# Gated attention and pooling branches, output projection, residual and final normalisation

A Trainium2 kernel in Tile, and a series of changes to it. Each change is traced through the code, then its result is given.

The front part normalises and transposes the rows, projects them slab by slab with operands split into a high and a low F32R part, and runs the attention and pooling branches from generators that `run` interleaves. The branch results go to DRAM tiles such as `aT_d` and `bT_d`, and the merge gates to `sm_d`. The closing part multiplies the results by the branch and output weights with a seven-product block scheme, whose weight forms are built step by step through the two `wraw` slots and whose partial sums sit in four `kept` slots. Under `tc.manual_schedule` the tensor, vector, scalar and sync engines keep the order of the code, and semaphores follow from the tracked accesses. A last loop over eight row pairs forms the output product, adds the residual in `xts`, and scales the rows by the reciprocal of their root mean square.

## The inputs

The reference program's inputs, by name, type and shape:

~~~text
x_prompt: float32 [1, 2048, 1024]
x_sample: float32 [1, 64, 1024]
cache_k: float32 [1, 1, 4096, 8, 128]
cache_v: float32 [1, 1, 4096, 8, 128]
state_pool: float32 [1, 1, 15, 1024]
norm_g: float32 [1, 1024]
w_in: float32 [1, 1024, 8192]
w_pool: float32 [1, 4, 256, 256]
pool_scale: float32 [1, 1024]
w_br_a: float32 [1, 1024, 1024]
w_br_b: float32 [1, 1024, 1024]
w_out: float32 [1, 1024, 1024]
final_g: float32 [1024]
~~~

## The kernel

This version passes the check below. Parts that the changes do not touch are left out, as marked.

~~~python
from contextlib import ExitStack
import concourse.bass as bass
import concourse.tile as tile
from concourse import bass_utils, mybir
from concourse.masks import make_identity
from concourse._compat import with_exitstack
F32 = mybir.dt.float32
F32R = mybir.dt.float32r
AF = mybir.ActivationFunctionType
ALU = mybir.AluOpType
PSUM = bass.MemoryType.PSUM
DRAM = bass.MemoryType.DRAM
P = 128
D = 1024
KT = D // P
H = 8
DH = 128
SEQ = 2048
DEC = 64
PAST = 4096
RA = SEQ // 2 + DEC
RB = SEQ // 2
R = SEQ + DEC
WINDOWS = (2, 4, 8, 16)
BUF = 15
EPS = 1e-6
SCALE = DH ** -0.5
NEG = -1e30
OFF_Q, OFF_K, OFF_V, OFF_GA, OFF_U, OFF_GB, OFF_M = (i * 1024 for i in range(7))
GROUPS_A = ((0, 512), (512, 256), (768, 320))
GROUPS_B = ((0, 512), (512, 512))
FINE_A = ((0, 256), (256, 256), (512, 256), (768, 320))
FINE_B = ((0, 256), (256, 256), (512, 256), (768, 256))
NR = 352
WFORMS = ("b11", "b21", "t2", "t1", "t3", "b22", "t4")
# ... lines 36 to 42 left out
):
# ... lines 44 to 50 left out
    dram = ctx.enter_context(tc.tile_pool(name="dram", bufs=1, space=DRAM))
    aT_d = dram.tile([D, R], F32, name="aT_d")
    bT_d = dram.tile([D, R], F32, name="bT_d")
    gb_d = dram.tile([D, R], F32, name="gb_d")
    sm_d = dram.tile([2 * D, R], F32, name="sm_d")
    mp_d = dram.tile([D, R], F32, name="mp_d")
    m_d = dram.tile([D, R], F32, name="m_d")
    tw_d = dram.tile([3, 4, D // 2, D // 2], F32, name="tw_d")
    const = ctx.enter_context(tc.tile_pool(name="const", bufs=1))
    ident = const.tile([P, P], F32, name="ident")
    make_identity(nc, ident)
    identr = const.tile([P, P], F32R, name="identr")
    rstd = const.tile([P, 17], F32, name="rstd")
    def split(hi, lo, src, eng=None):
        if eng == "v":
            nc.vector.tensor_copy(hi, src)
        else:
            nc.scalar.copy(hi, src)
        (nc.gpsimd if eng == "g" else nc.vector).tensor_tensor(lo, src, hi.bitcast(F32), op=ALU.subtract)
    def rsqrt_of_mean(out, ss, tmp):
        v = tmp[0]
        nc.vector.tensor_scalar(v, ss, 1.0 / D, EPS, op0=ALU.mult, op1=ALU.add)
        nc.scalar.activation(tmp[1], v, AF.Sqrt)
        nc.vector.reciprocal(out, tmp[1])
        nc.vector.tensor_tensor(tmp[1], out, out, op=ALU.mult)
        nc.vector.tensor_tensor(tmp[1], tmp[1], v, op=ALU.mult)
        nc.vector.tensor_scalar(tmp[1], tmp[1], -0.5, 1.5, op0=ALU.mult, op1=ALU.add)
        nc.vector.tensor_tensor(out, out, tmp[1], op=ALU.mult)
    def row_tile(half, i):
        if half == 0 and i == 8:
            return xs, DEC
        r0 = half * 1024 + i * P
        return xp[r0:r0 + P], P
    clock = [0.0]
    waiting = []
    def mm_ns(n):
        return max(107.0, n * 0.4167)
    def defer(delay, fn):
        waiting.append((clock[0] + delay, fn))
    def settle(final=False):
        for w in [w for w in waiting if final or w[0] <= clock[0]]:
            waiting.remove(w)
            clock[0] += w[1]() or 0.0
    def run(*gens):
        gens = [[g, t, 0.0] for g, t in gens if g is not None]
        while gens:
            g = min(gens, key=lambda x: x[2] / x[1])
            try:
                ns = next(g[0])
                g[2] += ns
                clock[0] += ns
            except StopIteration:
                gens.remove(g)
            settle()
    def chain(*gs):
        for g in gs:
            yield from g
    def take(gen, ns):
        t = 0.0
        while t < ns:
            try:
                d = next(gen)
            except StopIteration:
                return
            t += d
            yield d
    with ExitStack() as front:
        pool = front.enter_context(tc.tile_pool(name="front", bufs=1, side="left"))
        psum = front.enter_context(tc.tile_pool(name="fpsum", bufs=2, space=PSUM))
        sidex = ExitStack()
        side = sidex.enter_context(tc.tile_pool(name="side", bufs=1, side="right"))
        attx = ExitStack()
        attp = attx.enter_context(tc.tile_pool(name="attp", bufs=1, side="right"))
        def stage(name):
            return side.tile([P, 528], F32, name=name, tag="st", bufs=4)
        def outgoing(name):
            return pool.tile([P, 512], F32, name=name, tag="out", bufs=3)
        mask2 = side.tile([P, DEC], F32R, name="mask2")
        ident2 = side.tile([P, DEC], F32, name="ident2")
        pscale = side.tile([P, KT], F32, name="pscale")
        icnt = side.tile([P, 16], F32, name="icnt")
        hist = side.tile([P, KT, BUF], F32, name="hist")
        shist = side.tile([P, KT, BUF], F32, name="shist")
        ss = pool.tile([P, 17], F32, name="ss")
        sq = [pool.tile([P, 17], F32, name=f"sq{i}") for i in range(2)]
        nc.vector.memset(ss, 1.0)
        nc.scalar.activation(sq[0], ss, AF.Sqrt)
        hhi = pool.tile([P, KT, RA], F32R, name="hhi")
        hlo = pool.tile([P, KT, RA], F32R, name="hlo")
        def square_sum(c, b, m, xt):
            jk = attp.tile([P, 528], F32, name="jk", tag="be", bufs=8)
            acc = pool.tile([P, 1], F32, name="acc", tag="acc", bufs=4)
            nc.scalar.activation(jk[0:m, 0:512], xt[0:m, 0:512], AF.Square,
                                 accum_out=ss[0:m, c:c + 1] if b == 0 else acc[0:m])
            if b == 1:
                nc.vector.tensor_tensor(ss[0:m, c:c + 1], ss[0:m, c:c + 1], acc[0:m], op=ALU.add)
        def root(c0, n):
            rsqrt_of_mean(rstd[:, c0:c0 + n], ss[:, c0:c0 + n], [t[:, c0:c0 + n] for t in sq])
        def load_x(half, i, b, t):
            src, m = row_tile(half, i)
            nc.sync.dma_start(t[0:m, 0:512], src[:, b * 512:(b + 1) * 512])
            return m
        def norm_gain():
            g = []
            for b in range(2):
                g.append(attp.tile([P, 528], F32, name="g_bc", tag="be", bufs=8))
                nc.sync.dma_start(g[b][:, 0:512], norm_g[0:1, b * 512:(b + 1) * 512].broadcast_to([P, 512]))
            return g
        def normalise(half, i, b, m, xt, gain):
            c = half * 9 + i
            x = xt[0:m, 0:512]
            if b and c > 1:
                nc.vector.tensor_scalar(x, x, rstd[0:m, c:c + 1], None, op0=ALU.mult)
                nc.gpsimd.tensor_tensor(x, x, gain[b][0:m, 0:512], op=ALU.mult)
            else:
                nc.vector.scalar_tensor_tensor(x, x, rstd[0:m, c:c + 1], gain[b][0:m, 0:512],
                                               op0=ALU.mult, op1=ALU.mult)
        def transposed_h(i, b, m, xt):
            tr = psum.tile([P, 512], F32, name="tr")
            trv = tr.rearrange("p (j r) -> p j r", j=4)
            for j in range(4):
                nc.tensor.transpose(trv[:, j, 0:m], xt[0:m, j * P:(j + 1) * P], ident[0:m, 0:m])
            split(hhi[:, b * 4:b * 4 + 4, i * P:i * P + m], hlo[:, b * 4:b * 4 + 4, i * P:i * P + m],
                  trv[:, :, 0:m])
            return 436.0
        x0 = {}
        gain0 = []
        def prepare_x0(i0, i1):
            for i in range(i0, i1):
                m = DEC if i == 8 else P
                if 4 <= i < 8:
                    both = attp.tile([P, 2, 512], F32, name="xt2", tag="v", bufs=4)
                for b in range(2):
                    if i < 4:
                        xt = attp.tile([P, 512], F32, name="xt", tag=("khi", "klo")[b], bufs=4)
# ... lines 186 to 198 left out
        def build_h0(i0, i1):
            for i in range(i0, i1):
                for b in range(2):
                    yield transposed_h(i, b, DEC if i == 8 else P, x0[i, b])
        def stats1():
            for i in range(8):
                for b in range(2):
                    xt = stage("xs")
                    load_x(1, i, b, xt)
                    square_sum(9 + i, b, P, xt)
                yield 1.0
            root(9, 8)
        def build_h1(i0, i1):
            gain = norm_gain()
            for i in range(i0, i1):
                for b in range(2):
                    xt = attp.tile([P, 528], F32, name="xb", tag="be", bufs=8)
                    load_x(1, i, b, xt)
                    normalise(1, i, b, P, xt, gain)
                    yield transposed_h(i, b, P, xt)
        def load_w(src, kts, width, eng=None):
            whi = pool.tile([P, kts, width], F32R, name="whi", tag="whi", bufs=2)
            wlo = pool.tile([P, kts, width], F32R, name="wlo", tag="wlo", bufs=2)
            sv = src.rearrange("(k p) c -> p k c", p=P)
            step = 512 // width
            for k in range(0, kts, step):
                raw = pool.tile([P, step, width], F32, name="raw", tag="raw", bufs=3)
# ... lines 226 to 228 left out
        def proj(groups, slabs, eng=None):
            ws = [load_w(win[:, col:col + P], KT, P, eng) for col, _ in slabs]
            for g, (c0, n) in enumerate(groups):
                for (whi, wlo), (_, evac) in zip(ws, slabs):
                    ps = psum.tile([P, 512], F32, name="pj")
                    for k in range(KT):
                        nc.tensor.matmul(ps[:, 0:n], whi[:, k], hhi[:, k, c0:c0 + n], start=k == 0, stop=False)
                        nc.tensor.matmul(ps[:, 0:n], whi[:, k], hlo[:, k, c0:c0 + n], start=False, stop=False)
                        nc.tensor.matmul(ps[:, 0:n], wlo[:, k], hhi[:, k, c0:c0 + n], start=False, stop=k == KT - 1)
                        if k == KT - 1:
                            evac(g, c0, n, ps)
                        if k % 2:
                            yield 6 * mm_ns(n)
        def groups_of(half):
            return GROUPS_A if half == 0 else GROUPS_B
        def slab_ns(half):
            return 24 * sum(mm_ns(n) for _, n in groups_of(half))
        def gate_evac(half, dst, row, silu):
            def evac(g, c0, n, ps):
                s = outgoing("sgm")
                nc.scalar.activation(s[:, 0:n], ps[:, 0:n], AF.Sigmoid)
                if silu:
                    nc.vector.tensor_tensor(s[:, 0:n], ps[:, 0:n], s[:, 0:n], op=ALU.mult)
                r0 = half * RA + c0
                nc.sync.dma_start(dst[row:row + P, r0:r0 + n], s[:, 0:n])
            return evac
        def merge_gate(half, c):
            return (OFF_M + c * P, gate_evac(half, sm_d, c * P, False))
        def branch_gate(half, c):
            return (OFF_GB + c * P, gate_evac(half, gb_d, c * P, True))
        def pool_group(half, gi):
# ... lines 260 to 262 left out
            wraw = pool.tile([P, 2, 256], F32, name="wraw", tag="raw", bufs=3)
            nc.sync.dma_start(wraw, w_pool[0, gi].rearrange("(k p) c -> p k c", p=P))
            wphi = side.tile([P, 2, 256], F32R, name="wphi")
            wplo = side.tile([P, 2, 256], F32R, name="wplo")
            split(wphi, wplo, wraw)
            def pooled(hi, lo, t0, n, ext, start):
                cur, width = ext, 1
                while width < w:
                    nxt = side.tile([P, 528], F32, name=f"s{2 * width}")
# ... lines 272 to 284 left out
            def evac_u(s):
                c = gi * 2 + s
                def evac(g, c0, n, ps):
                    hi = side.tile([P, 512], F32R, name="phi", tag="qhi", bufs=3)
                    lo = side.tile([P, 512], F32R, name="plo", tag="qlo", bufs=3)
# ... lines 290 to 309 left out
                    if s == 1:
                        for t in range(2):
                            row, r0 = (gi * 2 + t) * P, half * RA + c0
                            gates[t, g] = attp.tile([P, 528], F32, name="gbl", tag="be", bufs=8)
# ... lines 314 to 317 left out
            def mapped(g, c0, n, s):
                r0 = half * RA + c0
                c = gi * 2 + s
                pb = psum.tile([P, 512], F32, name="z")
# ... lines 322 to 333 left out
        def tail_out(c, src, dst):
            tr = psum.tile([P, 512], F32, name="tr")
            nc.tensor.transpose(tr[0:BUF, 0:P], src, ident)
            t = side.tile([P, P], F32, name="tl", tag="sgs", bufs=2)
            nc.scalar.copy(t[0:BUF], tr[0:BUF, 0:P])
            nc.sync.dma_start(dst[0, 0, :, c * P:(c + 1) * P], t[0:BUF])
            return 107.0
        def constants():
            nc.vector.tensor_copy(identr, ident)
            mtmp = side.tile([P, P], F32, name="mtmp", tag="sgs", bufs=2)
# ... lines 344 to 351 left out
        def load_state():
# ... lines 353 to 357 left out
            def turned():
                tr = psum.tile([P, 512], F32, name="tr")
                for c in range(KT):
                    nc.tensor.transpose(tr[:, c * 16:c * 16 + BUF], sts[c // 4][0:BUF, c % 4 * P:(c % 4 + 1) * P],
                                        ident[0:BUF, 0:BUF])
                nc.vector.tensor_copy(shist, tr[:, 0:P].rearrange("p (c b) -> p c b", c=KT)[:, :, 0:BUF])
# ... lines 364 to 367 left out
        sq_d = [dram.tile([P, DEC], F32, name=f"sq_d{i}") for i in range(H)]
        sg_d = [dram.tile([P, DEC], F32, name=f"sg_d{i}") for i in range(H)]
        sk_d = [dram.tile([P, DEC], F32, name=f"sk_d{i}") for i in range(H)]
        sv_d = [dram.tile([DEC, P], F32, name=f"sv_d{i}") for i in range(H)]
        def kchunk():
            return (attp.tile([P, 512], F32R, name="khi", tag="khi", bufs=4),
                    attp.tile([P, 512], F32R, name="klo", tag="klo", bufs=4))
        def vchunk():
            t = attp.tile([P, 2, 512], F32R, name="v", tag="v", bufs=4)
            return t[:, 0], t[:, 1]
        def natural(src, rows, dst):
            tr = psum.tile([P, 512], F32, name="tr")
            nt = (rows + P - 1) // P
            m = min(rows, P)
            for j in range(nt):
                nc.tensor.transpose(tr[0:m, j * P:(j + 1) * P], src[:, j * m:(j + 1) * m], ident)
            nat = outgoing("nat")
            nc.scalar.copy(nat[0:m, 0:nt * P], tr[0:m, 0:nt * P])
            for t in dst:
                nc.sync.dma_start(t.rearrange("(j p) d -> p j d", p=m),
                                    nat[0:m, 0:nt * P].rearrange("p (j d) -> p j d", d=P))
            return nat
        def head_proj(half, hd, fine=False):
# ... lines 391 to 394 left out
            def staged(g, c0, n, ps):
                st = stage("kst")
                nc.scalar.copy(st[:, 0:n], ps[:, 0:n])
                return st, min(n, 1024 - c0), c0 // 512, c0 % 512
            def spill(kind, c, o, src):
                if half == 0:
                    if o == 0:
                        kvd[kind, hd, c] = dram.tile([P, 512], F32, name=f"{kind}d{hd}_{c}")
                    n = src.shape[-1]
                    nc.sync.dma_start(kvd[kind, hd, c][:, o:o + n], src)
            def evac_k(g, c0, n, ps):
# ... lines 406 to 411 left out
                if npr < n:
                    nc.sync.dma_start(sk_d[hd], st[:, npr:n])
                def rows():
                    r0 = half * 1024 + c0
                    natural(st[:, 0:npr], npr, [kp[r0:r0 + npr, hd, :]])
                    if npr < n:
                        natural(st[:, npr:n], DEC, [ksm[:, hd, :]])
                    return n * 0.85
                defer(6500 if fine else 2500, rows)
            def evac_v(g, c0, n, ps):
                st, npr, c, o = staged(g, c0, n, ps)
                if o == 0:
                    out["v"][c0h + c] = vchunk()
                vhi, vlo = out["v"][c0h + c]
                def rows():
                    r0 = half * 1024 + c0
                    nat = natural(st[:, 0:npr], npr, [vp[r0:r0 + npr, hd, :]])
                    split(vhi[:, o:o + npr], vlo[:, o:o + npr], nat[:, 0:npr], "v")
                    spill("v", c, o, nat[:, 0:npr])
                    if npr < n:
                        natural(st[:, npr:n], DEC, [vsm[:, hd, :], sv_d[hd]])
                    return n * 0.85
                defer(6500 if fine else 2500, rows)
            def evac_q(g, c0, n, ps):
                npr = min(n, 1024 - c0)
                blk, b0 = c0h + c0 // 512, c0 % 512
                if b0 == 0:
                    out["q"][blk] = (side.tile([P, 512], F32R, name="qhi", tag="qhi", bufs=3),
                                     side.tile([P, 512], F32R, name="qlo", tag="qlo", bufs=3))
                qhi, qlo = out["q"][blk]
                split(qhi[:, b0:b0 + npr], qlo[:, b0:b0 + npr], ps[:, 0:npr])
                if npr < n:
                    t = side.tile([P, P], F32, name="qsm", tag="sgs", bufs=2)
                    nc.scalar.copy(t[:, 0:DEC], ps[:, npr:n])
                    nc.sync.dma_start(sq_d[hd], t[:, 0:DEC])
            def evac_g(g, c0, n, ps):
                npr = min(n, 1024 - c0)
                blk, b0 = c0h + c0 // 512, c0 % 512
                if b0 == 0:
                    turn[0] += 1
                    out["g"][blk] = side.tile([P, 528], F32, name="sga", tag=f"s{2 << turn[0] % 4}")
# ... lines 453 to 455 left out
                if npr < n:
                    t = side.tile([P, P], F32, name="gsm", tag="sgs", bufs=2)
# ... lines 458 to 468 left out
        def strictly_causal(t, fill):
            nc.gpsimd.affine_select(out=t, in_=t, compare_op=ALU.is_gt, fill=fill, base=0,
                                    pattern=[[-1, P]], channel_multiplier=1)
        def weights_of_block(z, off, carry, diag=False, be=None):
            if be is None:
                be = attp.tile([P, 528], F32, name="be", tag="be", bufs=8)
            om = attp.tile([P, 513], F32, name="om", tag="om", bufs=3)
# ... lines 476 to 486 left out
            nxt = attp.tile([P, 1], F32, name="carry", tag="carry", bufs=10)
# ... lines 488 to 490 left out
        def split_weights():
            t = attp.tile([P, 2, 512], F32R, name="a", tag="a", bufs=2)
            return t[:, 0], t[:, 1]
        class Stream:
# ... lines 495 to 503 left out
            def head_ns(self, hd):
                return sum(3 * mm_ns(P * (i + 1)) + (4 - i) * 109 + 3 * mm_ns(P * (4 - i)) if c == qb else 1732.0
                           for h_, qb, c, i in self.units if h_ == hd)
            def scores(self, n):
# ... lines 508 to 510 left out
                for cc in range(2 * self.half - 1, -1, -1):
                    if cc in out["k"]:
                        continue
                    for kind, chunk in (("k", kchunk), ("v", vchunk)):
                        raw = attp.tile([P, 512], F32, name=f"{kind}back", tag=f"{kind}raw", bufs=2)
# ... lines 516 to 522 left out
                z = psum.tile([P, 512], F32, name="z")
# ... lines 524 to 530 left out
            def transposes(self, n):
                hd, qb, c, j = self.units[n]
                i0 = j if c == qb else 0
                tr = psum.tile([P, 512], F32, name="tr")
# ... lines 535 to 541 left out
            def products(self, n):
# ... lines 543 to 546 left out
                if first:
                    self.acc = psum.tile([P, 512], F32, name="att")
# ... lines 549 to 571 left out
        def sample_stream():
            units = [(hp, c) for hp in range(H // 2) for c in range(PAST // 512, -1, -1)]
            NEW = PAST // 512
            st = {}
            qs, gs, accs, carry = {}, {}, {}, {}
            def keys(n):
# ... lines 578 to 580 left out
                if c == NEW:
                    t = attp.tile([P, 2, 2, DEC], F32, name="sin", bufs=1)
# ... lines 583 to 585 left out
                    gs[hp] = attp.tile([P, 2, DEC], F32, name="sgin", bufs=2)
                    for hh in range(2):
                        nc.sync.dma_start(gs[hp][:, hh, :], sg_d[2 * hp + hh])
                    q2 = [attp.tile([P, 2, P], F32R, name=nm, bufs=1) for nm in ("q2", "q2h")]
# ... lines 590 to 601 left out
                for e in range(2):
                    raw = attp.tile([P, 2, 2 * P], F32, name="kraw", bufs=2)
# ... lines 604 to 606 left out
                for hh in range(2):
                    tr = psum.tile([P, 512], F32, name="tr")
# ... lines 609 to 614 left out
            def scores(n):
# ... lines 616 to 622 left out
                be = attp.tile([P, 528], F32, name="be", tag="be", bufs=8)
                for hh in range(2):
                    khi, klo = ks[hh]
                    z = psum.tile([P, 512], F32, name="z")
# ... lines 627 to 635 left out
                for e in range(1 if new else 2):
                    raw = attp.tile([P, 2, 2 * P], F32, name="vraw", bufs=2)
                    v = attp.tile([P, 2, 2, 2, P], F32R, name="v2", tag="v", bufs=4)
# ... lines 639 to 650 left out
            def transposes(n):
# ... lines 652 to 655 left out
                tr = psum.tile([P, 512], F32, name="tr")
                for j in range(nt):
                    nc.tensor.transpose(tr[0:m, j * P:(j + 1) * P], be[:, off + j * m:off + (j + 1) * m], ident)
                a = attp.tile([P, 4, 2, 2, DEC], F32R, name="a2", tag="a", bufs=2)
# ... lines 660 to 663 left out
            def products(n):
                hp, c = units[n]
                a, vs, m, nt = st.pop(n)
                if c == NEW:
                    accs[0] = psum.tile([P, 512], F32, name="att")
# ... lines 669 to 675 left out
                if c == 0:
                    parts = []
                    for hh in range(2):
                        o = side.tile([P, P], F32, name="as", tag="sgs", bufs=2)
# ... lines 680 to 682 left out
                    def done():
                        tr = psum.tile([P, 512], F32, name="tr")
# ... lines 685 to 705 left out
        SAMPLE_NS = 32 * 3070.0 + 4 * 1500.0
# ... lines 707 to 756 left out
        wright = ctx.enter_context(tc.tile_pool(name="wright", bufs=1, side="right"))
        rform = ctx.enter_context(tc.tile_pool(name="rform", bufs=1, side="right"))
        wpool = {nm: wright for nm in WFORMS[:4]}
        weights = (w_br_a[0], w_br_b[0], w_out[0])
        def kept_tile(name):
            return rform.tile([P, 2, NR], F32, name=name, tag="kept", bufs=4)
        def differences(t):
            return ((0, t["b11"], t["b12"], t["b11"]), (2, t["b12"], t["b22"], t["b12"]),
                    (1, t["b22"], t["b22"], t["b11"]), (3, t["b21"], t["b21"], t["b22"]))
# ... lines 766 to 775 left out
        def sums_step(i, k):
            t = {}
            for h in range(2):
                r = h * 512 + k * P
                raw = wright.tile([P, 2, 512], F32, name="wraw", bufs=2)
                nc.sync.dma_start(raw, weights[i][r:r + P, :].rearrange("p (j c) -> p j c", j=2))
                for j in range(2):
                    t[f"b{h + 1}{j + 1}"] = raw[:, j]
            def compute():
                for j, out, x, y in differences(t):
                    nc.vector.tensor_tensor(out, x, y, op=ALU.subtract)
                    nc.gpsimd.dma_start(tw_d[i, j, k * P:(k + 1) * P, :], out)
            return compute
        def pinned(ins, pin):
            if pin:
                tc.keep_in_program_order(ins)
        def form_half(i, nm, k, pin=False):
            if nm[0] == "t":
                src = tw_d[i, int(nm[1]) - 1]
            else:
                r, c = (int(x) - 1 for x in nm[1:])
                src = weights[i][r * 512:(r + 1) * 512, c * 512:(c + 1) * 512]
            raw = wright.tile([P, 2, 512], F32, name="wraw", bufs=2)
            pinned(nc.sync.dma_start(raw, src[k * P:(k + 2) * P].rearrange("(k p) c -> p k c", p=P)), pin)
            def halves():
                if k == 0:
                    wf[i, nm] = [wpool[nm].tile([P, 4, 512], F32R, name=f"{nm}{part}") for part in ("hi", "lo")]
                hi, lo = (t[:, k:k + 2] for t in wf[i, nm])
                pinned(nc.scalar.copy(hi, raw), pin)
                pinned(nc.vector.tensor_tensor(lo, raw, hi.bitcast(F32), op=ALU.subtract), pin)
            return halves
        def forms(i, nms, pin=False):
            todo = [(nm, k) for nm in nms for k in (0, 2)]
            ahead = [form_half(i, *h, pin) for h in todo[:2]]
            yield 1.0
            for n in range(len(todo)):
                ahead.pop(0)()
                if n + 2 < len(todo):
                    ahead.append(form_half(i, *todo[n + 2], pin))
                yield 1.0
        def row_form():
            return [rform.tile([P, 4, NR], F32R, name=nm, bufs=2) for nm in ("rhi", "rlo")]
        wf, rf = {}, {}
        def before_closing():
            yield from weight_sums(0)
            yield from weight_sums(1)
            for p in range(2):
                hi, lo = rf[p] = row_form()
                for k in (0, 2):
                    raw = wright.tile([P, 2, 512], F32, name="wraw", bufs=2)
                    src = aT_d[p * 512 + k * P:p * 512 + (k + 2) * P, 0:NR].rearrange("(k p) r -> p k r", p=P)
                    nc.sync.dma_start(raw[:, :, 0:NR], src)
                    split(hi[:, k:k + 2], lo[:, k:k + 2], raw[:, :, 0:NR])
                    yield 1.0
            yield from forms(0, ("b11", "b21", "t1", "t2"), True)
        run((chain(*[proj(GROUPS_B, [merge_gate(1, c)]) for c in range(1, 2 * KT)]), 15 * slab_ns(1)),
            (before_closing(), 21.0))
        settle(True)
    wleft = ctx.enter_context(tc.tile_pool(name="wleft", bufs=1, side="left"))
    wpool.update((nm, wleft) for nm in WFORMS[4:])
    def product(ps, stat, mov, first, cols, rows):
        for k in range(4):
            nc.tensor.matmul(ps, stat[0][:, k, cols], mov[0][:, k, rows], start=first and k == 0, stop=False,
                             skip_group_check=True)
            nc.tensor.matmul(ps, stat[0][:, k, cols], mov[1][:, k, rows], start=False, stop=False,
                             skip_group_check=True)
            nc.tensor.matmul(ps, stat[1][:, k, cols], mov[0][:, k, rows], start=False, stop=k == 3,
                             skip_group_check=True)
    E = mybir.EngineType
    bpsum = ctx.enter_context(tc.tile_pool(name="bpsum", bufs=2, space=PSUM))
    ahead = {}
    def kept(ps, name):
        t = kept_tile(name)
        if len(ps.shape) == 2:
            t = t.rearrange("p a b -> p (a b)")[0:ps.shape[0], 0:ps.shape[1]]
        nc.scalar.copy(t, ps)
        return t
    pairs = [(half * RA + i * P, half * 1024 + i * P) for half in range(2) for i in range(0, 8, 2)]
    merged, of, s34 = {}, {}, {}
    def fetch(n):
        r0 = pairs[n][0]
        merged[n] = [pool.tile([P, 4, 256], F32, name=nm) for nm in ("mt", "mb")]
        for h in range(2):
            nc.sync.dma_start(merged[n][h], m_d[h * 512:(h + 1) * 512, r0:r0 + 256].rearrange("(k p) r -> p k r", p=P))
    def residual(src, m):
        xt = pool.tile([P, D], F32, name="xo", bufs=4)
        nc.sync.dma_start(xt[0:m], src)
        return xt
    def residuals(n):
        r = pairs[n][1]
        return [residual(xp[r + i * P:r + (i + 1) * P], P) for i in range(2)]
    def blocks(n):
        top, bot = merged[n]
        return top[:, :, 0:P], bot[:, :, 0:P], top[:, :, P:], bot[:, :, P:]
    def group(n, names, srcs):
        hi, lo = (t.rearrange("p a b -> p (a b)")[:, 0:len(names) * 512].rearrange("p (j k c) -> p j k c", k=4, c=P)
                  for t in row_form())
        for j, (nm, src) in enumerate(zip(names, srcs)):
            split(hi[:, j], lo[:, j], src)
            of[n, nm] = (hi[:, j], lo[:, j])
    def out_a(n):
        r11, r12, r21, r22 = blocks(n)
        group(n, ("a11", "a12"), (r11, r12))
    def sum_tile(name):
        t = gates.tile([P, 2, NR], F32, name=name, tag="mp", bufs=3)
        return t.rearrange("p a b -> p (a b)")[:, 0:512].rearrange("p (k c) -> p k c", k=4)
    def out_b(n):
        r11, r12, r21, r22 = blocks(n)
        s1, s2 = sum_tile("s1"), sum_tile("s2")
        s34[n] = [kept_tile(nm).rearrange("p a b -> p (a b)")[:, 0:512].rearrange("p (k c) -> p k c", k=4)
                  for nm in ("s3", "s4")]
        nc.vector.tensor_tensor(s1, r21, r22, op=ALU.add)
        nc.vector.tensor_tensor(s2, s1, r11, op=ALU.subtract)
        group(n, ("s2", "s1"), (s2, s1))
        nc.vector.tensor_tensor(s34[n][0], r11, r21, op=ALU.subtract)
        nc.vector.tensor_tensor(s34[n][1], r12, s2, op=ALU.subtract)
    def out_c(n):
        group(n, ("s3", "s4"), s34.pop(n))
    def out_d(n):
        t = wright.tile([P, 2, 512], F32R, name="a22", tag="wraw", bufs=2)
        of[n, "a22"] = [t[:, j].rearrange("p (k c) -> p k c", k=4) for j in range(2)]
        split(*of[n, "a22"], blocks(n)[3])
    with tc.manual_schedule(engines={E.PE, E.DVE, E.Activation, E.SP}):
        gates = ctx.enter_context(tc.tile_pool(name="gates", bufs=1, side="left"))
        rowx = ExitStack()
        rowp = rowx.enter_context(tc.tile_pool(name="rowp", bufs=1, side="left"))
# ... lines 902 to 905 left out
        def load_rows(s, nm):
            i, t, _ = order[s]
            src = (aT_d, bT_d)[i]
            a, b = int(nm[1]) - 1, int(nm[2]) - 1
            raws[nm] = rowp.tile([P, 4, NR], F32, name=nm)
            r0 = (2 * t + a) * NR
            nc.sync.dma_start(raws[nm], src[b * 512:(b + 1) * 512, r0:r0 + NR].rearrange("(k p) r -> p k r", p=P))
        def sum3():
            raws["s3"] = rowp.tile([P, 4, NR], F32, name="s3")
            nc.vector.tensor_tensor(raws["s3"], raws["r11"], raws["r21"], op=ALU.subtract)
        def sum12():
            nc.vector.tensor_tensor(raws["r21"], raws["r21"], raws["r22"], op=ALU.add)
            nc.vector.tensor_tensor(raws["r11"], raws["r21"], raws["r11"], op=ALU.subtract)
        def sum4():
            nc.vector.tensor_tensor(raws["r12"], raws["r12"], raws["r11"], op=ALU.subtract)
        def make(s):
            if s < len(order):
                rf[s] = row_form()
                split(rf[s][0], rf[s][1], raws[("r11", "r12", "r11", "r21", "s3", "r12", "r22")[order[s][2]]])
            elif s == len(order):
                out_a(0)
            else:
                out_b(0)
        def where(n):
            i, t, a, c = leave[n]
            return i, c, slice((2 * t + a) * NR, (2 * t + a + 1) * NR)
        def load_gate(n):
            if n < len(leave):
                i, c, rs = where(n)
                sgs_[n] = gates.tile([P, 2, NR], F32, name="sg", bufs=5)
                r0 = i * D + c * P
                nc.sync.dma_start(sgs_[n], sm_d[r0:r0 + 2 * P, rs].rearrange("(j p) r -> p j r", p=P))
        def load_other(n):
            if n < len(leave) and leave[n][0]:
                i, c, rs = where(n)
                mps[n] = gates.tile([P, 2, NR], F32, name="mp", bufs=3)
                nc.sync.dma_start(mps[n], mp_d[c * P:(c + 2) * P, rs].rearrange("(j p) r -> p j r", p=P))
        count = [0]
        def emit(src, other):
            n = count[0]
            count[0] += 1
            i, c, rs = where(n)
            sg = sgs_.pop(n)
            if other is not None:
                nc.vector.tensor_tensor(other, src, other, op=ALU.add)
                src = other
            nc.vector.tensor_tensor(sg, src, sg, op=ALU.mult)
            if i:
                nc.vector.tensor_tensor(sg, sg, mps.pop(n), op=ALU.add)
            nc.gpsimd.dma_start((mp_d, m_d)[i][c * P:(c + 2) * P, rs].rearrange("(j p) r -> p j r", p=P), sg)
            load_other(n + 2)
            load_gate(n + 3)
        when = {}
        for i, base, nms, at in ((0, 2, WFORMS[4:], [5, 6, 7, 8, 9, 10]),
                                 (1, 28, WFORMS, [30 + (8 * h) // 5 for h in range(14)]),
                                 (2, 70, WFORMS, [71 + h for h in range(10)] + [85, 86, 87, 88])):
            when.setdefault(base, []).append((i, nms))
            for h in at:
                when.setdefault(h, []).append(None)
        sums_at = {11 + 4 * k: k for k in range(4)}
        def weights_at(h):
            if h - 2 in sums_at:
                pending.pop()()
            for w in when.get(h, ()):
                if w is not None:
                    wnext[0] = forms(*w)
                next(wnext[0])
            if h in sums_at:
                pending.append(sums_step(2, sums_at[h]))
# ... lines 975 to 983 left out
        for s, (i, t, p) in enumerate(order):
            r = rf.pop(s)
            more = s - p + 7 < len(order)
            for cc in range(2):
                if p == 0:
                    xs_[cc] = bpsum.tile([P, 2, 512], F32, name="x")
                elif p in (1, 3):
                    ys_[cc] = bpsum.tile([P, 2, 512], F32, name="y")
# ... lines 992 to 1001 left out
                elif p == 2:
                    x2[cc] = kept(out, "x2")
                elif p == 3:
                    x5[cc] = kept(out, "x5")
                elif p == 4:
                    emit(out, x5[cc])
                elif p == 5:
                    emit(out, x2[cc])
                else:
                    emit(out, None)
                if cc == 1:
                    make(s + 2)
                    if p == 0:
                        sum4()
                    if more and p == 5:
                        sum3()
                    if more and p == 6:
                        sum12()
                if not more and (p, cc) == (4, 1):
                    rowx.close()
                    pool = ctx.enter_context(tc.tile_pool(name="back", bufs=1, side="left"))
                    fetch(0)
                weights_at(2 * s + cc)
                if more and (p, cc) in ((2, 0), (3, 0), (5, 0), (5, 1)):
                    load_rows(s + 7 - p, {2: "r11", 3: "r21", 5: ("r12", "r22")[cc]}[p])
                if not more and (p, cc) == (5, 1):
                    xts = residuals(0)
        left, right, whole, cols = slice(0, 512), slice(512, 1024), slice(0, 512), slice(0, P)
        g_bc = []
        done = []
        def norm_sums(i):
            xt, m, _ = done[i]
            for b in range(2):
                jk = pool.tile([P, 512], F32, name="bjk")
                nc.scalar.activation(jk[0:m], xt[0:m, b * 512:(b + 1) * 512], AF.Square,
                                     accum_out=acc[b][0:m, i:i + 1])
        def norm_root(n=2, m=P):
            nc.vector.tensor_tensor(acc[0][0:m, 0:n], acc[0][0:m, 0:n], acc[1][0:m, 0:n], op=ALU.add)
            nc.vector.tensor_scalar(acc[2][0:m, 0:n], acc[0][0:m, 0:n], 1.0 / D, EPS, op0=ALU.mult, op1=ALU.add)
            nc.scalar.activation(acc[3][0:m, 0:n], acc[2][0:m, 0:n], AF.Sqrt)
        def norm_scale(n=2, m=P):
            v, tmp, out = (acc[j][0:m, 0:n] for j in (2, 3, 4))
            nc.vector.reciprocal(out, tmp)
            nc.vector.tensor_tensor(tmp, out, out, op=ALU.mult)
            nc.vector.tensor_tensor(tmp, tmp, v, op=ALU.mult)
            nc.vector.tensor_scalar(tmp, tmp, -0.5, 1.5, op0=ALU.mult, op1=ALU.add)
            nc.vector.tensor_tensor(out, out, tmp, op=ALU.mult)
            for i in range(n):
                xt, m, dst = done[i]
                for b in range(2):
                    bs = slice(b * 512, (b + 1) * 512)
                    nc.vector.scalar_tensor_tensor(xt[0:m, bs], xt[0:m, bs], acc[4][0:m, i:i + 1], g_bc[b][0:m],
                                                   op0=ALU.mult, op1=ALU.mult)
                    nc.gpsimd.dma_start(dst[:, bs], xt[0:m, bs])
        def join(xt, bs, ps, other):
            if other is None:
                nc.vector.tensor_tensor(xt[:, bs], ps, xt[:, bs], op=ALU.add)
                return
            nc.vector.tensor_tensor(other, ps, other, op=ALU.add)
            if n:
                nc.vector.tensor_tensor(xt[:, bs], xt[:, bs], other, op=ALU.add)
            else:
                late.append((xt, bs, other))
        def add_late():
            while late:
                xt, bs, other = late.pop(0)
                nc.vector.tensor_tensor(xt[:, bs], xt[:, bs], other, op=ALU.add)
        late = []
        def accumulator(nm):
            return bpsum.tile([P, 2, 512], F32, name=nm)[:, 0]
        for n, (_, r) in enumerate(pairs):
            wo = {nm: wf.get((2, nm)) for nm in WFORMS}
            f = {nm: of.pop((n, nm)) for nm in ("a11", "a12", "s2", "s1")}
            last = n + 1 == len(pairs)
            x = accumulator("x")
            product(x, f["a11"], wo["b11"], True, cols, whole)
            x1 = kept(x, "x1")
            if n:
                norm_sums(1)
            else:
                weights_at(85)
            z = accumulator("y")
            product(z, f["a12"], wo["b21"], True, cols, whole)
            join(xts[0], left, z, x1)
            if n:
                norm_root()
            else:
                weights_at(86)
            out_c(n)
            f.update((nm, of.pop((n, nm))) for nm in ("s3", "s4"))
            if not last:
                fetch(n + 1)
            else:
                tail = [pool.tile([P, 4, 256], F32, name=nm) for nm in ("mt", "mb")]
                for h in range(2):
                    src = m_d[h * 512:(h + 1) * 512, 1024:RA].rearrange("(k p) r -> p k r", p=P)
                    nc.sync.dma_start(tail[h][:, :, 0:DEC], src)
            product(x, f["s2"], wo["t2"], False, cols, whole)
            x2 = kept(x, "x2")
            if n:
                norm_scale()
            else:
                weights_at(87)
            y = accumulator("y")
            product(y, f["s1"], wo["t1"], True, cols, whole)
            x5 = kept(y, "x5")
            if n == 0:
                weights_at(88)
                out_d(0)
                wo["t4"] = wf[2, "t4"]
                acc = [pool.tile([P, 2], F32, name=f"acc{i}") for i in range(5)]
                for b in range(2):
                    t = gates.tile([P, 2, NR], F32, name="fg_bc", tag="sg", bufs=5)
                    g_bc.append(t.rearrange("p a b -> p (a b)")[:, 0:512])
                    nc.sync.dma_start(g_bc[b], final_g.rearrange("(a d) -> a d", a=1)[:, b * 512:(b + 1) * 512].broadcast_to([P, 512]))
            if not last:
                out_a(n + 1)
            else:
                both = row_form()
                for h in range(2):
                    both[h] = both[h].rearrange("p a b -> p (a b)")[:, 0:512].rearrange("p (k c) -> p k c", k=4)
                    split(both[h][:, :, 0:DEC], both[h][:, :, DEC:P], tail[h][:, :, 0:DEC])
            product(x, f["s3"], wo["t3"], False, cols, whole)
            join(xts[1], right, x, x5)
            nxt = residuals(n + 1) if not last else [residual(xs, DEC)]
            product(y, f["s4"], wf[2, "b22"], False, cols, whole)
            join(xts[0], right, y, x2)
            add_late()
            done = [(xts[i], P, yp[r + i * P:r + (i + 1) * P]) for i in range(2)]
            if not last:
                out_b(n + 1)
            product(x, of.pop((n, "a22")), wo["t4"], False, cols, whole)
            norm_sums(0)
            join(xts[1], left, x, None)
            if not last:
                out_d(n + 1)
            xts = nxt
        xt = xts[0]
        norm_sums(1)
        norm_root()
        for b, terms in enumerate((((0, "b11"), (1, "b21")), ((0, "b11"), (0, "t1"), (1, "b22")))):
            ps = accumulator("x")
            left_to_do = 4 * len(terms)
# ... lines 1145 to 1161 left out
_INS = ['x_prompt', 'x_sample', 'cache_k', 'cache_v', 'state_pool', 'norm_g', 'w_in', 'w_pool',
        'pool_scale', 'w_br_a', 'w_br_b', 'w_out', 'final_g']
_OUTS = [((1, SEQ, D), 'float32'), ((1, DEC, D), 'float32'),
         ((1, 1, SEQ, H, DH), 'float32'), ((1, 1, SEQ, H, DH), 'float32'), ((1, 1, BUF, D), 'float32'),
         ((1, 1, DEC, H, DH), 'float32'), ((1, 1, DEC, H, DH), 'float32'), ((1, 1, BUF, D), 'float32')]
def kernel(**inputs):
# ... lines 1168 to 1174 left out
    for name in _INS:
        a = _np.ascontiguousarray(inputs[name])
        arrays[f"in_{name}_dram"] = a
        args.append(nc.dram_tensor(f"in_{name}_dram", a.shape, _mybir.dt.from_np(a.dtype), kind="ExternalInput").ap())
    for i, (shape, dtype) in enumerate(_OUTS):
        dt = _mybir.dt.from_np(_np.dtype(dtype))
        args.append(nc.dram_tensor(f"out_{i}_dram", shape, dt, kind="ExternalOutput").ap())
# ... lines 1182 to 1187 left out
~~~

## The check

Each version is built for the chip and then run in the instruction-level simulator with its race detector on. The run must end, and the outputs must be finite and agree with the reference within bounds. A version can fail by a data race (a PSUM bank conflict among them), a semaphore race, a deadlock, NaN or inf, wrong values, a read of memory that it has not written, or a refusal by the build. The simulator fills memory that was never written with NaN and refuses most reads of bytes that still belong to an earlier tile. Tile gives a tile its slot at its first write; tiles of one tag take their slots in the order in which the code first writes them, while other ready work may be reordered; a deadlock over slots is found when the kernel is built.

## Change 1, to the kernel above

~~~diff
--- before.py
+++ after.py
@@ -958,7 +958,7 @@
         when = {}
         for i, base, nms, at in ((0, 2, WFORMS[4:], [5, 6, 7, 8, 9, 10]),
                                  (1, 28, WFORMS, [30 + (8 * h) // 5 for h in range(14)]),
-                                 (2, 70, WFORMS, [71 + h for h in range(10)] + [85, 86, 87, 88])):
+                                 (2, 70, WFORMS, [71 + h for h in range(10)] + [83, 84, 85, 87])):
             when.setdefault(base, []).append((i, nms))
             for h in at:
                 when.setdefault(h, []).append(None)
@@ -1024,7 +1024,7 @@
                 weights_at(2 * s + cc)
                 if more and (p, cc) in ((2, 0), (3, 0), (5, 0), (5, 1)):
                     load_rows(s + 7 - p, {2: "r11", 3: "r21", 5: ("r12", "r22")[cc]}[p])
-                if not more and (p, cc) == (5, 1):
+                if not more and (p, cc) == (6, 0):
                     xts = residuals(0)
         left, right, whole, cols = slice(0, 512), slice(512, 1024), slice(0, 512), slice(0, P)
         g_bc = []
~~~

The change moves the last four scheduled steps that form the w_out halves from 85, 86, 87, 88 to 83, 84, 85, 87, and issues residuals(0) one half-step later. Two things are to be checked: whether weights_at is called with every listed step, so that both halves of t4 are written before product reads them, and whether xts is loaded before the first join reads it.

`WFORMS` has seven names, so `forms` for matrix 2 has 14 halves. Ten are taken at steps 71 to 80; the four left are `b22` at `k` 0 and 2, then `t4` at `k` 0 and 2. `weights_at(2 * s + cc)` runs over 2 branches, 3 row groups and 7 products, so `s` is 0 to 41 and the steps are 0 to 83. The pair loop then calls 85, 86, 87 and 88. No call passes 84. Steps 83 and 85 form `b22`, 87 forms the first half of `t4`, and the fourteenth half is never formed.

At `k == 0` the new `t4` tiles take the slots that held matrix 1's `t4`, and only planes 0 and 1 are written. `product(x, of.pop((n, "a22")), wo["t4"], False, cols, whole)` runs `k` to 3. At `k` 2, `mov[0]` reads planes of `t4hi` that still belong to the earlier tile.

`residuals(0)` moves from step 81 to step 82, still ahead of every `join`, so `xts` holds. The `t4` read is refused; a chip would multiply by stale `w_br_b` forms.

Verdict: it reads memory that it has not written, or goes out of bounds.

Result: the version read memory that it had not written, or went out of bounds.

~~~text
RuntimeError: Attempt to read data for sbuf tensor t4hi_27266 (id: 3756) accessed memory that's potentially conflicting with
  - t4hi_26017 (line 802, id: 3621)
~~~

## Change 2, to the kernel above

~~~diff
--- before.py
+++ after.py
@@ -879,14 +879,19 @@
     def sum_tile(name):
         t = gates.tile([P, 2, NR], F32, name=name, tag="mp", bufs=3)
         return t.rearrange("p a b -> p (a b)")[:, 0:512].rearrange("p (k c) -> p k c", k=4)
-    def out_b(n):
+    def out_b(n, held=None, then=None):
         r11, r12, r21, r22 = blocks(n)
-        s1, s2 = sum_tile("s1"), sum_tile("s2")
+        s1 = sum_tile("s1")
+        nc.vector.tensor_tensor(s1, r21, r22, op=ALU.add)
+        if held:
+            held()
+        s2 = sum_tile("s2")
+        nc.vector.tensor_tensor(s2, s1, r11, op=ALU.subtract)
+        group(n, ("s2", "s1"), (s2, s1))
+        if then:
+            then()
         s34[n] = [kept_tile(nm).rearrange("p a b -> p (a b)")[:, 0:512].rearrange("p (k c) -> p k c", k=4)
                   for nm in ("s3", "s4")]
-        nc.vector.tensor_tensor(s1, r21, r22, op=ALU.add)
-        nc.vector.tensor_tensor(s2, s1, r11, op=ALU.subtract)
-        group(n, ("s2", "s1"), (s2, s1))
         nc.vector.tensor_tensor(s34[n][0], r11, r21, op=ALU.subtract)
         nc.vector.tensor_tensor(s34[n][1], r12, s2, op=ALU.subtract)
     def out_c(n):
@@ -922,10 +927,6 @@
             if s < len(order):
                 rf[s] = row_form()
                 split(rf[s][0], rf[s][1], raws[("r11", "r12", "r11", "r21", "s3", "r12", "r22")[order[s][2]]])
-            elif s == len(order):
-                out_a(0)
-            else:
-                out_b(0)
         def where(n):
             i, t, a, c = leave[n]
             return i, c, slice((2 * t + a) * NR, (2 * t + a + 1) * NR)
@@ -941,7 +942,7 @@
                 mps[n] = gates.tile([P, 2, NR], F32, name="mp", bufs=3)
                 nc.sync.dma_start(mps[n], mp_d[c * P:(c + 2) * P, rs].rearrange("(j p) r -> p j r", p=P))
         count = [0]
-        def emit(src, other):
+        def emit(src, other, hold=False):
             n = count[0]
             count[0] += 1
             i, c, rs = where(n)
@@ -950,11 +951,15 @@
                 nc.vector.tensor_tensor(other, src, other, op=ALU.add)
                 src = other
             nc.vector.tensor_tensor(sg, src, sg, op=ALU.mult)
-            if i:
-                nc.vector.tensor_tensor(sg, sg, mps.pop(n), op=ALU.add)
-            nc.gpsimd.dma_start((mp_d, m_d)[i][c * P:(c + 2) * P, rs].rearrange("(j p) r -> p j r", p=P), sg)
-            load_other(n + 2)
-            load_gate(n + 3)
+            def leaves():
+                if i:
+                    nc.vector.tensor_tensor(sg, sg, mps.pop(n), op=ALU.add)
+                nc.gpsimd.dma_start((mp_d, m_d)[i][c * P:(c + 2) * P, rs].rearrange("(j p) r -> p j r", p=P), sg)
+                load_other(n + 2)
+                load_gate(n + 3)
+            if hold:
+                return leaves
+            leaves()
         when = {}
         for i, base, nms, at in ((0, 2, WFORMS[4:], [5, 6, 7, 8, 9, 10]),
                                  (1, 28, WFORMS, [30 + (8 * h) // 5 for h in range(14)]),
@@ -1007,8 +1012,15 @@
                     emit(out, x5[cc])
                 elif p == 5:
                     emit(out, x2[cc])
+                elif s + 1 < len(order):
+                    emit(out, None)
+                elif cc == 0:
+                    held = emit(out, None, True)
+                    out_a(0)
                 else:
-                    emit(out, None)
+                    tail = emit(out, None, True)
+                    out_b(0, held)
+                    tail()
                 if cc == 1:
                     make(s + 2)
                     if p == 0:
@@ -1076,6 +1088,9 @@
             x = accumulator("x")
             product(x, f["a11"], wo["b11"], True, cols, whole)
             x1 = kept(x, "x1")
+            if n == 1:
+                norm_sums(0)
+                out_d(1)
             if n:
                 norm_sums(1)
             else:
@@ -1114,9 +1129,9 @@
                     t = gates.tile([P, 2, NR], F32, name="fg_bc", tag="sg", bufs=5)
                     g_bc.append(t.rearrange("p a b -> p (a b)")[:, 0:512])
                     nc.sync.dma_start(g_bc[b], final_g.rearrange("(a d) -> a d", a=1)[:, b * 512:(b + 1) * 512].broadcast_to([P, 512]))
-            if not last:
+            if n and not last:
                 out_a(n + 1)
-            else:
+            if last:
                 both = row_form()
                 for h in range(2):
                     both[h] = both[h].rearrange("p a b -> p (a b)")[:, 0:512].rearrange("p (k c) -> p k c", k=4)
@@ -1126,14 +1141,17 @@
             nxt = residuals(n + 1) if not last else [residual(xs, DEC)]
             product(y, f["s4"], wf[2, "b22"], False, cols, whole)
             join(xts[0], right, y, x2)
-            add_late()
+            if n == 0:
+                out_a(1)
             done = [(xts[i], P, yp[r + i * P:r + (i + 1) * P]) for i in range(2)]
             if not last:
                 out_b(n + 1)
+            add_late()
             product(x, of.pop((n, "a22")), wo["t4"], False, cols, whole)
-            norm_sums(0)
+            if n:
+                norm_sums(0)
             join(xts[1], left, x, None)
-            if not last:
+            if n and not last:
                 out_d(n + 1)
             xts = nxt
         xt = xts[0]
~~~

The change splits emit and out_b so their parts interleave, moves out_a(0), out_a(1), out_d(1) and the first pair's norm_sums(0) later, and calls add_late after out_b. Two things are to be checked: whether s1 and s2 of out_b(0) get mp slots around held and tail, and whether s3 and s4 of out_b(1) get kept slots with x1, x5 and x2 awaiting add_late.

Tag `mp` has three slots. Each `emit` loads number `n + 2`, so at the last two emits only their own two `mp` tiles are outstanding. `s1` of `out_b(0)` takes the third slot, `held()` reads and frees the older tile, `s2` takes that slot, and `tail()` reads the last tile afterwards. This place holds.

Tag `kept` has four slots. In pair 0, `x1`, `x2` and `x5` each take one, and `join` with `n` equal to 0 adds `ps` into them and appends them to `late`, so their last readers are the three adds of `add_late`. The earlier `s3` and `s4` were read in `out_c(0)`, which leaves one slot. In `out_b(1)` the write of `s3` takes it, and the write of `s4` finds none.

The next slot comes back when `add_late` reads `x1`, `x5` or `x2`. Those adds are vector instructions written after `out_b(n + 1)`. `tc.manual_schedule` keeps that engine in code order, and the Trainium skill (PSUM — Partial Sum Buffer) calls its queue strict FIFO. `s4` waits for the adds and the adds stand behind `s4`: a deadlock.

Verdict: it deadlocks.

Result: the version deadlocked.

~~~text
DeadlockException: Deadlock detected!
Tile s4_27346 (needed by I-27348, InstTensorTensor from kernel.py::896) is waiting for a slot of tag 'kept' of pool 'rform' (bufs=4); all of that tag's slots are held by s3_27345, x1_27216, x2_27264, x5_27283.
Tile mb_27416 (needed by I-27418, InstDMACopy from kernel.py::859) is waiting for a slot of tag 'mb' (without tag= or offset=, a tile's tag is its name) of pool 'back' (bufs=1); all of that tag's slots are held by mb_27249.
If the tiles on a line above must be live at the same time, raise bufs= for their tag or give some of them another tag.
  line 1200, in kernel: with _tile.TileContext(nc) as tc:
~~~

## Change 3, to the kernel above

~~~diff
--- before.py
+++ after.py
@@ -879,14 +879,19 @@
     def sum_tile(name):
         t = gates.tile([P, 2, NR], F32, name=name, tag="mp", bufs=3)
         return t.rearrange("p a b -> p (a b)")[:, 0:512].rearrange("p (k c) -> p k c", k=4)
-    def out_b(n):
+    def out_b(n, held=None, then=None):
         r11, r12, r21, r22 = blocks(n)
-        s1, s2 = sum_tile("s1"), sum_tile("s2")
+        s1 = sum_tile("s1")
+        nc.vector.tensor_tensor(s1, r21, r22, op=ALU.add)
+        if held:
+            held()
+        s2 = sum_tile("s2")
+        nc.vector.tensor_tensor(s2, s1, r11, op=ALU.subtract)
+        group(n, ("s2", "s1"), (s2, s1))
+        if then:
+            then()
         s34[n] = [kept_tile(nm).rearrange("p a b -> p (a b)")[:, 0:512].rearrange("p (k c) -> p k c", k=4)
                   for nm in ("s3", "s4")]
-        nc.vector.tensor_tensor(s1, r21, r22, op=ALU.add)
-        nc.vector.tensor_tensor(s2, s1, r11, op=ALU.subtract)
-        group(n, ("s2", "s1"), (s2, s1))
         nc.vector.tensor_tensor(s34[n][0], r11, r21, op=ALU.subtract)
         nc.vector.tensor_tensor(s34[n][1], r12, s2, op=ALU.subtract)
     def out_c(n):
@@ -922,10 +927,6 @@
             if s < len(order):
                 rf[s] = row_form()
                 split(rf[s][0], rf[s][1], raws[("r11", "r12", "r11", "r21", "s3", "r12", "r22")[order[s][2]]])
-            elif s == len(order):
-                out_a(0)
-            else:
-                out_b(0)
         def where(n):
             i, t, a, c = leave[n]
             return i, c, slice((2 * t + a) * NR, (2 * t + a + 1) * NR)
@@ -941,7 +942,7 @@
                 mps[n] = gates.tile([P, 2, NR], F32, name="mp", bufs=3)
                 nc.sync.dma_start(mps[n], mp_d[c * P:(c + 2) * P, rs].rearrange("(j p) r -> p j r", p=P))
         count = [0]
-        def emit(src, other):
+        def emit(src, other, hold=False):
             n = count[0]
             count[0] += 1
             i, c, rs = where(n)
@@ -950,11 +951,15 @@
                 nc.vector.tensor_tensor(other, src, other, op=ALU.add)
                 src = other
             nc.vector.tensor_tensor(sg, src, sg, op=ALU.mult)
-            if i:
-                nc.vector.tensor_tensor(sg, sg, mps.pop(n), op=ALU.add)
-            nc.gpsimd.dma_start((mp_d, m_d)[i][c * P:(c + 2) * P, rs].rearrange("(j p) r -> p j r", p=P), sg)
-            load_other(n + 2)
-            load_gate(n + 3)
+            def leaves():
+                if i:
+                    nc.vector.tensor_tensor(sg, sg, mps.pop(n), op=ALU.add)
+                nc.gpsimd.dma_start((mp_d, m_d)[i][c * P:(c + 2) * P, rs].rearrange("(j p) r -> p j r", p=P), sg)
+                load_other(n + 2)
+                load_gate(n + 3)
+            if hold:
+                return leaves
+            leaves()
         when = {}
         for i, base, nms, at in ((0, 2, WFORMS[4:], [5, 6, 7, 8, 9, 10]),
                                  (1, 28, WFORMS, [30 + (8 * h) // 5 for h in range(14)]),
@@ -1007,8 +1012,15 @@
                     emit(out, x5[cc])
                 elif p == 5:
                     emit(out, x2[cc])
+                elif s + 1 < len(order):
+                    emit(out, None)
+                elif cc == 0:
+                    held = emit(out, None, True)
+                    out_a(0)
                 else:
-                    emit(out, None)
+                    tail = emit(out, None, True)
+                    out_b(0, held)
+                    tail()
                 if cc == 1:
                     make(s + 2)
                     if p == 0:
@@ -1076,6 +1088,9 @@
             x = accumulator("x")
             product(x, f["a11"], wo["b11"], True, cols, whole)
             x1 = kept(x, "x1")
+            if n == 1:
+                norm_sums(0)
+                out_d(1)
             if n:
                 norm_sums(1)
             else:
@@ -1114,9 +1129,9 @@
                     t = gates.tile([P, 2, NR], F32, name="fg_bc", tag="sg", bufs=5)
                     g_bc.append(t.rearrange("p a b -> p (a b)")[:, 0:512])
                     nc.sync.dma_start(g_bc[b], final_g.rearrange("(a d) -> a d", a=1)[:, b * 512:(b + 1) * 512].broadcast_to([P, 512]))
-            if not last:
+            if n and not last:
                 out_a(n + 1)
-            else:
+            if last:
                 both = row_form()
                 for h in range(2):
                     both[h] = both[h].rearrange("p a b -> p (a b)")[:, 0:512].rearrange("p (k c) -> p k c", k=4)
@@ -1126,14 +1141,16 @@
             nxt = residuals(n + 1) if not last else [residual(xs, DEC)]
             product(y, f["s4"], wf[2, "b22"], False, cols, whole)
             join(xts[0], right, y, x2)
-            add_late()
+            if n == 0:
+                out_a(1)
             done = [(xts[i], P, yp[r + i * P:r + (i + 1) * P]) for i in range(2)]
             if not last:
-                out_b(n + 1)
+                out_b(n + 1, then=add_late)
             product(x, of.pop((n, "a22")), wo["t4"], False, cols, whole)
-            norm_sums(0)
+            if n:
+                norm_sums(0)
             join(xts[1], left, x, None)
-            if not last:
+            if n and not last:
                 out_d(n + 1)
             xts = nxt
         xt = xts[0]
~~~

The change splits emit and out_b so their parts interleave, delays out_a(0), out_a(1), out_d(1) and the first pair's norm_sums(0), and runs add_late inside out_b(1). Two things are to be checked: whether add_late releases x1, x5 and x2 before s3 and s4 need their kept slots, and whether held releases an mp slot before s2 needs it while tail is outstanding.

When pair 0 reaches `out_b(n + 1, then=add_late)`, `late` has three entries, for `x1`, `x5` and `x2`, which hold three of the four `kept` slots. The earlier `s3` and `s4` have been read by the splits of `out_c(0)`. `out_b` first writes `s1`, `s2` and the row forms, none of which uses `kept`. Then `then()` issues the three adds, and only after them come the first writes of `s3` and `s4`. The adds and these writes are vector instructions, kept in code order. `s3` can take the free slot, and `s4` waits for an add that is already ahead of it. The waits point backwards.

At the last product step two `mp` tiles are outstanding out of three slots, because each `emit` loads only number `n + 2`. `s1` takes the third. `held()` adds the older tile into its `sg` and frees it, and `s2` is first written after that. The tile of `tail` keeps the remaining slot until `tail()`.

`norm_sums(0)` and `out_d(1)` stand early in pair 1, where `done` still names pair 0 and `fetch(n + 1)` has not yet reused the slots of `merged[1]`.

Verdict: it passes the check.

Result: the version passed the check.

## Change 4, to the kernel above

~~~diff
--- before.py
+++ after.py
@@ -417,7 +417,7 @@
                     if npr < n:
                         natural(st[:, npr:n], DEC, [ksm[:, hd, :]])
                     return n * 0.85
-                defer(6500 if fine else 2500, rows)
+                defer(2500, rows)
             def evac_v(g, c0, n, ps):
                 st, npr, c, o = staged(g, c0, n, ps)
                 if o == 0:
@@ -431,7 +431,7 @@
                     if npr < n:
                         natural(st[:, npr:n], DEC, [vsm[:, hd, :], sv_d[hd]])
                     return n * 0.85
-                defer(6500 if fine else 2500, rows)
+                defer(2500, rows)
             def evac_q(g, c0, n, ps):
                 npr = min(n, 1024 - c0)
                 blk, b0 = c0h + c0 // 512, c0 % 512
@@ -786,32 +786,28 @@
                     nc.vector.tensor_tensor(out, x, y, op=ALU.subtract)
                     nc.gpsimd.dma_start(tw_d[i, j, k * P:(k + 1) * P, :], out)
             return compute
-        def pinned(ins, pin):
-            if pin:
-                tc.keep_in_program_order(ins)
-        def form_half(i, nm, k, pin=False):
+        def form_half(i, nm, k):
             if nm[0] == "t":
                 src = tw_d[i, int(nm[1]) - 1]
             else:
                 r, c = (int(x) - 1 for x in nm[1:])
                 src = weights[i][r * 512:(r + 1) * 512, c * 512:(c + 1) * 512]
             raw = wright.tile([P, 2, 512], F32, name="wraw", bufs=2)
-            pinned(nc.sync.dma_start(raw, src[k * P:(k + 2) * P].rearrange("(k p) c -> p k c", p=P)), pin)
+            nc.sync.dma_start(raw, src[k * P:(k + 2) * P].rearrange("(k p) c -> p k c", p=P))
             def halves():
                 if k == 0:
                     wf[i, nm] = [wpool[nm].tile([P, 4, 512], F32R, name=f"{nm}{part}") for part in ("hi", "lo")]
-                hi, lo = (t[:, k:k + 2] for t in wf[i, nm])
-                pinned(nc.scalar.copy(hi, raw), pin)
-                pinned(nc.vector.tensor_tensor(lo, raw, hi.bitcast(F32), op=ALU.subtract), pin)
+                hi, lo = wf[i, nm]
+                split(hi[:, k:k + 2], lo[:, k:k + 2], raw)
             return halves
-        def forms(i, nms, pin=False):
+        def forms(i, nms):
             todo = [(nm, k) for nm in nms for k in (0, 2)]
-            ahead = [form_half(i, *h, pin) for h in todo[:2]]
+            ahead = [form_half(i, *h) for h in todo[:2]]
             yield 1.0
             for n in range(len(todo)):
                 ahead.pop(0)()
                 if n + 2 < len(todo):
-                    ahead.append(form_half(i, *todo[n + 2], pin))
+                    ahead.append(form_half(i, *todo[n + 2]))
                 yield 1.0
         def row_form():
             return [rform.tile([P, 4, NR], F32R, name=nm, bufs=2) for nm in ("rhi", "rlo")]
@@ -827,7 +823,7 @@
                     nc.sync.dma_start(raw[:, :, 0:NR], src)
                     split(hi[:, k:k + 2], lo[:, k:k + 2], raw[:, :, 0:NR])
                     yield 1.0
-            yield from forms(0, ("b11", "b21", "t1", "t2"), True)
+            yield from forms(0, ("b11", "b21", "t1", "t2"))
         run((chain(*[proj(GROUPS_B, [merge_gate(1, c)]) for c in range(1, 2 * KT)]), 15 * slab_ns(1)),
             (before_closing(), 21.0))
         settle(True)
@@ -958,7 +954,7 @@
         when = {}
         for i, base, nms, at in ((0, 2, WFORMS[4:], [5, 6, 7, 8, 9, 10]),
                                  (1, 28, WFORMS, [30 + (8 * h) // 5 for h in range(14)]),
-                                 (2, 70, WFORMS, [71 + h for h in range(10)] + [85, 86, 87, 88])):
+                                 (2, 70, WFORMS, [71 + h for h in range(10)] + [83, 84, 85, 87])):
             when.setdefault(base, []).append((i, nms))
             for h in at:
                 when.setdefault(h, []).append(None)
@@ -1024,7 +1020,7 @@
                 weights_at(2 * s + cc)
                 if more and (p, cc) in ((2, 0), (3, 0), (5, 0), (5, 1)):
                     load_rows(s + 7 - p, {2: "r11", 3: "r21", 5: ("r12", "r22")[cc]}[p])
-                if not more and (p, cc) == (5, 1):
+                if not more and (p, cc) == (6, 0):
                     xts = residuals(0)
         left, right, whole, cols = slice(0, 512), slice(512, 1024), slice(0, 512), slice(0, P)
         g_bc = []
@@ -1054,21 +1050,12 @@
                                                    op0=ALU.mult, op1=ALU.mult)
                     nc.gpsimd.dma_start(dst[:, bs], xt[0:m, bs])
         def join(xt, bs, ps, other):
-            if other is None:
-                nc.vector.tensor_tensor(xt[:, bs], ps, xt[:, bs], op=ALU.add)
-                return
-            nc.vector.tensor_tensor(other, ps, other, op=ALU.add)
-            if n:
+            if other is not None:
                 nc.vector.tensor_tensor(xt[:, bs], xt[:, bs], other, op=ALU.add)
-            else:
-                late.append((xt, bs, other))
-        def add_late():
-            while late:
-                xt, bs, other = late.pop(0)
-                nc.vector.tensor_tensor(xt[:, bs], xt[:, bs], other, op=ALU.add)
-        late = []
+            nc.vector.tensor_tensor(xt[:, bs], ps, xt[:, bs], op=ALU.add)
         def accumulator(nm):
             return bpsum.tile([P, 2, 512], F32, name=nm)[:, 0]
+        weights_at(84)
         for n, (_, r) in enumerate(pairs):
             wo = {nm: wf.get((2, nm)) for nm in WFORMS}
             f = {nm: of.pop((n, nm)) for nm in ("a11", "a12", "s2", "s1")}
@@ -1085,8 +1072,6 @@
             join(xts[0], left, z, x1)
             if n:
                 norm_root()
-            else:
-                weights_at(86)
             out_c(n)
             f.update((nm, of.pop((n, nm))) for nm in ("s3", "s4"))
             if not last:
@@ -1100,13 +1085,11 @@
             x2 = kept(x, "x2")
             if n:
                 norm_scale()
-            else:
-                weights_at(87)
             y = accumulator("y")
             product(y, f["s1"], wo["t1"], True, cols, whole)
             x5 = kept(y, "x5")
             if n == 0:
-                weights_at(88)
+                weights_at(87)
                 out_d(0)
                 wo["t4"] = wf[2, "t4"]
                 acc = [pool.tile([P, 2], F32, name=f"acc{i}") for i in range(5)]
@@ -1124,9 +1107,8 @@
             product(x, f["s3"], wo["t3"], False, cols, whole)
             join(xts[1], right, x, x5)
             nxt = residuals(n + 1) if not last else [residual(xs, DEC)]
-            product(y, f["s4"], wf[2, "b22"], False, cols, whole)
+            product(y, f["s4"], wo["b22"], False, cols, whole)
             join(xts[0], right, y, x2)
-            add_late()
             done = [(xts[i], P, yp[r + i * P:r + (i + 1) * P]) for i in range(2)]
             if not last:
                 out_b(n + 1)
~~~

The change shortens two defer delays, drops the program-order pins in forms, reschedules the last w_out halves and residuals(0), and makes join add directly into xt. Two things are to be checked: whether the unpinned loads and splits of form_half still turn over the wraw slots without deadlock, and whether all halves of b22 and t4 are formed before product reads them through wo.

`wraw` has two slots. `forms` issues two loads; each turn then runs one `halves`, whose copy and subtraction read the oldest raw tile, before it issues load `n + 2`. Without pins other ready work may move around them, but tiles of one tag are still first written in code order. Load `n + 2` waits for split `n`, and split `n` waits for a load that already owns its slot, so no circle forms. `out_d(0)`, which also uses `wraw`, follows `weights_at(87)`, when the last two raw tiles have been split at 85 and 87.

The last four halves of matrix 2 fall on 83, 84, 85 and 87. Step 83 is the product loop's last half-step, after its branch products, and `weights_at(84)` stands before the pair loop. Both halves of `b22` therefore precede `wo`, so `wo["b22"]` is set and complete. Steps 85 and 87 write `t4` before `wo["t4"] = wf[2, "t4"]`.

`join` adds `other` and then `ps` into `xt`, the same sum, and frees `x1`, `x5` and `x2` before `out_b(1)`. The shorter delays read the `st` tiles sooner.

Verdict: it passes the check.

Result: the version passed the check.

## Change 5, on top of change 3

~~~diff
--- before.py
+++ after.py
@@ -879,19 +879,14 @@
     def sum_tile(name):
         t = gates.tile([P, 2, NR], F32, name=name, tag="mp", bufs=3)
         return t.rearrange("p a b -> p (a b)")[:, 0:512].rearrange("p (k c) -> p k c", k=4)
-    def out_b(n, held=None, then=None):
+    def out_b(n):
         r11, r12, r21, r22 = blocks(n)
-        s1 = sum_tile("s1")
+        s1, s2 = sum_tile("s1"), sum_tile("s2")
+        s34[n] = [kept_tile(nm).rearrange("p a b -> p (a b)")[:, 0:512].rearrange("p (k c) -> p k c", k=4)
+                  for nm in ("s3", "s4")]
         nc.vector.tensor_tensor(s1, r21, r22, op=ALU.add)
-        if held:
-            held()
-        s2 = sum_tile("s2")
         nc.vector.tensor_tensor(s2, s1, r11, op=ALU.subtract)
         group(n, ("s2", "s1"), (s2, s1))
-        if then:
-            then()
-        s34[n] = [kept_tile(nm).rearrange("p a b -> p (a b)")[:, 0:512].rearrange("p (k c) -> p k c", k=4)
-                  for nm in ("s3", "s4")]
         nc.vector.tensor_tensor(s34[n][0], r11, r21, op=ALU.subtract)
         nc.vector.tensor_tensor(s34[n][1], r12, s2, op=ALU.subtract)
     def out_c(n):
@@ -1019,7 +1014,8 @@
                     out_a(0)
                 else:
                     tail = emit(out, None, True)
-                    out_b(0, held)
+                    held()
+                    out_b(0)
                     tail()
                 if cc == 1:
                     make(s + 2)
@@ -1088,9 +1084,6 @@
             x = accumulator("x")
             product(x, f["a11"], wo["b11"], True, cols, whole)
             x1 = kept(x, "x1")
-            if n == 1:
-                norm_sums(0)
-                out_d(1)
             if n:
                 norm_sums(1)
             else:
@@ -1143,14 +1136,14 @@
             join(xts[0], right, y, x2)
             if n == 0:
                 out_a(1)
+            add_late()
             done = [(xts[i], P, yp[r + i * P:r + (i + 1) * P]) for i in range(2)]
             if not last:
-                out_b(n + 1, then=add_late)
+                out_b(n + 1)
             product(x, of.pop((n, "a22")), wo["t4"], False, cols, whole)
-            if n:
-                norm_sums(0)
+            norm_sums(0)
             join(xts[1], left, x, None)
-            if n and not last:
+            if not last:
                 out_d(n + 1)
             xts = nxt
         xt = xts[0]
~~~

The change restores the single-piece out_b, runs held before out_b(0) and add_late before out_b(1), and returns norm_sums(0) and out_d(n + 1) to the end of the pair body. Two things are to be checked: whether s1 and s2 of out_b(0) get mp slots while tail is outstanding, and whether norm_sums(0) for the first pair reads xts[0] only after add_late has completed it.

At the last product step tag `mp` has three slots and two tiles outstanding, one for each of the last two emits, since every `emit` loads only number `n + 2`. The loop now calls `held()` before `out_b(0)`. Its add reads the older tile, so two slots are free when `s1` and `s2` are first written. The tile that `tail` will read keeps the third, and `tail()` needs no new slot because no further entry is left to load.

In pair 0, `xts[0]` receives two joins, the left half with `x1` and the right half with `x2`; `join` puts both in `late`. `add_late()` now stands after those joins and before `done` is set. `norm_sums(0)` comes later, after the `a22` product, and the final `join` touches only `xts[1]`. The scalar engine's read of `xts[0]` follows the vector adds as a tracked dependence, so it sees complete rows.

The same three adds free `x1`, `x5` and `x2` before `out_b(1)` writes `s3` and `s4`, so two of four `kept` slots suffice. `norm_sums(0)` runs once per pair, since the call under `n == 1` is gone.

Verdict: it passes the check.

Result: the version passed the check.
